# A change to a kernel

A Trainium2 kernel in Tile. Each change is traced through the code before it is run; then its result is given, and at the end why.

## The inputs

From the reference program:

~~~python
D_MODEL = 1024
BATCH = 1
SEQ = 2048
DEPTH = 1
MIX_WIDTH = D_MODEL
RWKV_WIDTH = MIX_WIDTH // 2
RWKV_HEAD_DIM = 64
RWKV_HEADS = RWKV_WIDTH // RWKV_HEAD_DIM
RWKV_DECAY_LORA = 64
RWKV_AAA_LORA = 64
RWKV_GATE_LORA = 128
RWKV_GN_EPS = 64e-5
GLA_WIDTH = MIX_WIDTH - RWKV_WIDTH
GLA_HEADS = 4
GLA_DV = GLA_WIDTH // GLA_HEADS
GLA_DK = GLA_DV // 2
GLA_KEY_WIDTH = GLA_HEADS * GLA_DK
GLA_GATE_LORA = 16
GLA_GATE_TEMP = 16.0
GLA_CHUNK = 64
CONV_WIDTH = 3
PLE_DIM = 256
D_FF = -(-8 * D_MODEL // (3 * 256)) * 256
NORM_EPS = 1e-6
RWKV_SPLITS = (RWKV_WIDTH, 2 * RWKV_WIDTH, 3 * RWKV_WIDTH,
               3 * RWKV_WIDTH + 2 * RWKV_DECAY_LORA,
               3 * RWKV_WIDTH + 2 * RWKV_DECAY_LORA + RWKV_AAA_LORA)
RWKV_IN_WIDTH = RWKV_SPLITS[-1] + RWKV_GATE_LORA
GLA_SPLITS = (2 * GLA_KEY_WIDTH + GLA_WIDTH, 2 * GLA_KEY_WIDTH + 2 * GLA_WIDTH)
GLA_IN_WIDTH = GLA_SPLITS[-1] + 2 * GLA_GATE_LORA
IN_WIDTH = RWKV_IN_WIDTH + GLA_IN_WIDTH
~~~

The reference program's inputs, by name, type and shape:

~~~text
x: float32 [1, 2048, 1024]
p: float32 [1, 1, 2048, 256]
norm_mix_pre: float32 [1, 1024]
norm_mix_post: float32 [1, 1024]
norm_ffn_pre: float32 [1, 1024]
norm_ffn_post: float32 [1, 1024]
norm_ple: float32 [1, 1024]
w_in: float32 [1, 1024, 3424]
rwkv_mu: float32 [1, 1856]
rwkv_w0: float32 [1, 2, 512]
rwkv_w_up: float32 [1, 2, 64, 512]
rwkv_a0: float32 [1, 512]
rwkv_a_up: float32 [1, 64, 512]
rwkv_g_up: float32 [1, 128, 512]
rwkv_k_k: float32 [1, 512]
rwkv_k_a: float32 [1, 512]
rwkv_r_k: float32 [1, 8, 64]
rwkv_ln_w: float32 [1, 512]
rwkv_ln_b: float32 [1, 512]
gla_conv: float32 [1, 3, 1, 1024]
gla_a_up: float32 [1, 2, 16, 256]
gla_a_b: float32 [1, 2, 256]
gla_norm: float32 [1, 128]
w_out: float32 [1, 1024, 1024]
ffn_gate: float32 [1, 1024, 2816]
ffn_up: float32 [1, 1024, 2816]
ffn_down: float32 [1, 2816, 1024]
ple_proj: float32 [1, 256, 1024]
ple_gate: float32 [1, 1024, 1024]
ple_gate_b: float32 [1, 1024]
~~~

## The kernel

This version passes the check below. Parts that the changes do not touch are left out, as marked.

~~~python
from contextlib import ExitStack
import concourse.bass as bass
import concourse.tile as tile
from concourse import mybir
from concourse.masks import make_identity
F32 = mybir.dt.float32
F32R = mybir.dt.float32r
U8 = mybir.dt.uint8
BF16 = mybir.dt.bfloat16
AF = mybir.ActivationFunctionType
ALU = mybir.AluOpType
PSUM = bass.MemoryType.PSUM
DRAM = bass.MemoryType.DRAM
T = 2048
D = 1024
KT = 8
NQ = 4
TQ = 512
XW = TQ + 2
NFT = 27
DFF = 2816
NFF = DFF // 128
KAPPA = 0.6065306597126334
EPS = 1e-6
GN_EPS = 64e-5
FT_W, FT_AL, FT_G = 0, 1, 2
def ft_rkv(i, p):
    return 3 + 4 * i + p
FT_Q, FT_K, FT_V, FT_GG = 15, 17, 19, 23
PV_MU = 0
PV_W0 = 15
PV_A0 = 23
PV_KK = 27
PV_KA = 31
PV_RK = 35
PV_LNW = 39
PV_LNB = 43
PV_CONV = 47
PV_AB = 71
PV_GN = 75
NPV = 76
class K:
    hp = 400
    order = "h p0 h p1 h p2 h p3".split(), "h h p0 h h p1 p2 p3".split()
def mm3(nc, out, ah, al, bh, bl, start, stop, **kw):
    nc.tensor.matmul(out, ah, bh, start=start, stop=False, **kw)
    nc.tensor.matmul(out, ah, bl, start=False, stop=False, **kw)
    nc.tensor.matmul(out, al, bh, start=False, stop=stop, **kw)
def setup(ctx, tc, k):
    nc = tc.nc
    c = ctx.enter_context(tc.tile_pool(name="const", bufs=1))
    k.const = c
    k.ident = c.tile([128, 128], F32, name="ident")
    make_identity(nc, k.ident)
    k.pv = c.tile([128, NPV], F32, name="pv")
    nc.sync.dma_start(k.pv, k.a["pv"])
    k.dT = c.tile([128, 4, 2, 32], F32, name="dT")
def col(k, i, n=1):
    return k.pv[:, i:i + n]
def phase_a(ctx, tc, k):
    nc = tc.nc
    V, S, G = nc.vector, nc.scalar, nc.gpsimd
    pool = lambda name, bufs=1, **kw: ctx.enter_context(tc.tile_pool(name=name, bufs=bufs, **kw))
# ... lines 64 to 70 left out
    ps = pool("psa", 3, space=PSUM)
# ... lines 72 to 74 left out
    mu1 = c.tile([128, 15], F32, name="mu1")
    V.tensor_scalar(mu1, col(k, PV_MU, 15), -1.0, 1.0, op0=ALU.mult, op1=ALU.add)
    muh = c.tile([128, 15], F32, name="muh")
    V.tensor_scalar(muh, col(k, PV_MU, 15), 0.5, None, op0=ALU.mult)
    w0h = c.tile([128, 8], F32, name="w0h")
    V.tensor_scalar(w0h, col(k, PV_W0, 8), 0.5, None, op0=ALU.mult)
    a0h = c.tile([128, 4], F32, name="a0h")
    V.tensor_scalar(a0h, col(k, PV_A0, 4), -0.5, None, op0=ALU.mult)
    kks = c.tile([128, 4], F32, name="kks")
    V.tensor_scalar(kks, col(k, PV_KK, 4), 0.7071067811865476, None, op0=ALU.mult)
    ka1 = c.tile([128, 4], F32, name="ka1")
    V.tensor_scalar(ka1, col(k, PV_KA, 4), -0.5, 1.0, op0=ALU.mult, op1=ALU.add)
    kah = c.tile([128, 4], F32, name="kah")
    V.tensor_scalar(kah, col(k, PV_KA, 4), -0.5, None, op0=ALU.mult)
    bo = c.tile([128, 128], F32, name="bo")
# ... lines 90 to 92 left out
    m64 = [c.tile([128, TQ], BF16, name=f"m64_{d}") for d in range(2)]
# ... lines 94 to 97 left out
    m128 = c.tile([128, TQ], BF16, name="m128")
# ... lines 99 to 102 left out
    sg16 = c.tile([128, 1], F32, name="sg16")
    V.memset(sg16[0:64], 0.0625)
    V.memset(sg16[64:128], -0.0625)
    nmix = c.tile([128, D], F32, name="nmix")
    nc.sync.dma_start(nmix, a["norm_mix_pre"].to_broadcast([128, D]))
    wup = c.tile([128, 512], F32, name="wup")
    nc.sync.dma_start(wup, a["w_up"])
    aup = c.tile([96, 512], F32, name="aup")
    nc.sync.dma_start(aup, a["a_up"])
    gup = c.tile([128, 512], F32, name="gup")
    nc.sync.dma_start(gup, a["g_up"])
    msk = c.tile([128, 8, 128], U8, name="msk")
    mf = pp.tile([128, TQ], F32, tag="u", bufs=2, name="mf")[:, :128]
    mg = pp.tile([128, TQ], F32, tag="u", bufs=2, name="mg")[:, :128]
    LV = [64, 32, 16, 8, 4, 2, 1]
    V.tensor_copy(msk[:, 7, :], k.ident)
    prev = None
    for li, n in enumerate([128] + LV):
# ... lines 121 to 126 left out
        if li > 0:
            d = pp.tile([128, TQ], F32, tag="s", bufs=2, name="mdiff")[:, :128]
# ... lines 129 to 131 left out
    kz = [c.tile([128, TQ], F32, name=f"kz{li}") for li in range(7)]
    for li in range(7):
        G.memset(kz[li], 0.0)
    SF = c.tile([64, 4, 128], F32, name="SF")
    V.memset(SF, 0.0)
    def weights(ft):
        wr = wp.tile([128, KT, 128], F32, tag="wr", name="wr")
        nc.sync.dma_start(wr, a["w_in"][ft])
        wh = wp.tile([128, KT, 128], F32R, tag="wh", name="wh")
        S.copy(wh, wr)
        wl = wp.tile([128, KT, 128], F32R, tag="wl", name="wl")
        G.tensor_sub(wl, wr, wh.bitcast(F32))
        return wh, wl
    def make_xn(q):
        t0 = q * TQ
        xh = xp.tile([128, KT, XW], F32R, tag="xh", bufs=k.xbufs, name="xh")
        xl = xp.tile([128, KT, XW], F32R, tag="xl", bufs=k.xbufs, name="xl")
        for i in range(5):
            n = 128 if i < 4 else 2
            xt = xp.tile([128, D], F32, tag="xt", bufs=2, name="xt")
# ... lines 152 to 160 left out
            st = xp.tile([128, 2], F32, tag="st", bufs=4, name="st")
            jk = zp.tile([128, D], BF16, tag="z", bufs=3, name="jk")
# ... lines 163 to 166 left out
            if i < 4:
                for g in range(2):
                    pt = ps.tile([128, 512], F32, tag="psz", name="pt")
# ... lines 170 to 175 left out
            else:
                pt = ps.tile([128, 512], F32, tag="psz", name="pt")
# ... lines 178 to 184 left out
    NB = [(0, 258), (258, 256)]
    def zmat(ft, x, tag="z", bufs=3):
        wh, wl = weights(ft)
        xh, xl = x
        z = zp.tile([128, XW], F32, tag=tag, bufs=bufs, name="z")
        for c0, n in NB:
            pz = ps.tile([128, 512], F32, tag="psz", name="pz")
            for j in range(KT):
                mm3(nc, pz[:, :n], wh[:, j], wl[:, j], xh[:, j, c0:c0 + n], xl[:, j, c0:c0 + n], j == 0, j == KT - 1)
            S.copy(z[:, c0:c0 + n], pz[:, :n])
        return z
    def mixed(z, i, out):
        s = pp.tile([128, TQ], F32, tag="s", bufs=2, name="s")
        G.tensor_add(s, z[:, 0:TQ], z[:, 2:TQ + 2])
        V.tensor_scalar(out, z[:, 1:TQ + 1], mu1[:, i:i + 1], None, op0=ALU.mult)
        V.scalar_tensor_tensor(out, s, muh[:, i:i + 1], out, op0=ALU.mult, op1=ALU.add)
        return out
    def tokmajor(f, dst, pool, tag):
        pt = pool.tile([128, 512], F32, tag=tag, name="pt")
        for j in range(4):
            nc.tensor.transpose(pt[:, 128 * j:128 * j + 128], f[:, 128 * j:128 * j + 128], k.ident)
        S.copy(dst, pt)
    def lora(q, x):
        tw = lp.tile([128, TQ], F32, tag="tw", name="tw")
        mixed(zmat(FT_W, x), 0, tw)
        S.activation(tw, tw, AF.Tanh)
        al = lp.tile([128, TQ], F32, tag="al", name="al")
        mixed(zmat(FT_AL, x), 1, al)
        sg = lp.tile([128, TQ], F32, tag="sg", name="sg")
        mixed(zmat(FT_G, x), 2, sg)
        S.activation(sg, sg, AF.Tanh, scale=0.5)
        V.tensor_scalar(sg, sg, 0.5, 0.5, op0=ALU.mult, op1=ALU.add)
        return tw, al, sg
    def rwkv_pair(q, p, x, lo):
# ... lines 219 to 221 left out
        t = lambda tag, bufs=1: pp.tile([128, TQ], F32, tag=tag, bufs=bufs, name=tag)
        cs = slice(p * 128, p * 128 + 128)
# ... lines 224 to 227 left out
        pg = ps2.tile([128, 512], F32, tag="ps2", name="pg")
# ... lines 229 to 239 left out
        pa = ps2.tile([128, 512], F32, tag="ps2", name="pa")
        nc.tensor.matmul(pa, aup[0:64, cs], al[0:64], start=True, stop=True)
        ta = t("ta")
        S.activation(ta, pa, AF.Tanh, bias=a0h[:, p:p + 1], scale=-0.5)
        sq = t("sq")
        S.activation(sq, kr, AF.Square, scale=col(k, PV_KK + p))
        pss = ps2.tile([128, 512], F32, tag="ps2", name="pss")
# ... lines 247 to 249 left out
        S.activation(sq, sq, AF.Exp, scale=-0.5)
# ... lines 251 to 261 left out
        V.scalar_tensor_tensor(rk[h0], r[h0], rks[h0], P1[h0], op0=ALU.mult, op1=ALU.mult)
        V.scalar_tensor_tensor(rk[h1], r[h1], rks[h1], P0[h1], op0=ALU.mult, op1=ALU.mult)
        pb = ps2.tile([128, 512], F32, tag="ps2", name="pb")
# ... lines 265 to 268 left out
        ch = lambda ap: ap.rearrange("p (c t) -> p c t", t=64)
        for d in range(2):
            pu = ps2.tile([128, 512], F32, tag="ps2", name="pu")
# ... lines 272 to 279 left out
            E = pp.tile([128, 8, 65], F32, tag="E", bufs=2, name="E")
# ... lines 281 to 285 left out
            st = pp.tile([128, 8, 2, 64], F32, tag="st", bufs=3, name="st")
# ... lines 287 to 289 left out
            st = pp.tile([128, 8, 2, 64], F32, tag="st", bufs=3, name="st")
# ... lines 291 to 293 left out
    def conv(z, i, out, eng):
        t = gp.tile([128, TQ], F32, tag="cv", bufs=1, name="cv")
        w = lambda j: col(k, PV_CONV + 8 * j + i)
        S.activation(t, z[:, 1:TQ + 1], AF.Identity, scale=w(1))
        V.scalar_tensor_tensor(t, z[:, 0:TQ], w(0), t, op0=ALU.mult, op1=ALU.add)
        V.scalar_tensor_tensor(t, z[:, 2:TQ + 2], w(2), t, op0=ALU.mult, op1=ALU.add)
        s = gp.tile([128, TQ], F32, tag="cs", bufs=2, name="cs")
        S.activation(s, t, AF.Tanh, scale=0.5)
        V.scalar_tensor_tensor(out, s, 1.0, t, op0=ALU.add, op1=ALU.mult)
    def gla(q, x, al):
        ts_ = slice(q * TQ, q * TQ + TQ)
        t = lambda tag, bufs=1, n=TQ: gp.tile([128, n], F32, tag=tag, bufs=bufs, name=tag)
        for i in range(2):
            ab = gp.tile([128, 2, TQ], F32, tag="ab", name="ab")
            bx = gp.tile([128, 2, TQ], F32, tag="bx", name="bx")
            for hh in range(2):
                h = 2 * i + hh
                pg = ps3.tile([128, 512], F32, tag="ps3", name="pgl")
# ... lines 312 to 345 left out
    def gla_head(q, h, b, q2, k2, vt):
        t = lambda tag, bufs=1: gp.tile([128, TQ], F32, tag=tag, bufs=bufs, name=tag)
        F_, B_ = slice(0, 64), slice(64, 128)
# ... lines 349 to 351 left out
        S.activation(qh, b, AF.Exp, scale=sg16)
# ... lines 353 to 357 left out
        S.activation(kh, kh, AF.Exp, scale=0.0625)
# ... lines 359 to 364 left out
        for li in (7, 0, 1, 2, 3, 4, 5, 6):
            pl = ps3.tile([128, 512], F32, tag="ps3", name="pl")
            if li == 7:
                lhs, rhs = k2, q2
            else:
# ... lines 370 to 376 left out
                G.tensor_sub(fv[:, :, n:2 * n], bv[:, :, n:2 * n], mid)
                S.activation(f, f, AF.Exp, scale=0.0625)
                rhs = t("qq", 2)
                G.tensor_mul(rhs, f, q2)
# ... lines 381 to 385 left out
            for j in range(4):
                js = slice(128 * j, 128 * j + 128)
                nc.tensor.matmul(pl[:, js], lhs[:, js], rhs[:, js], start=True, stop=True)
            mk = msk[:, li, :].unsqueeze(1).to_broadcast([128, 4, 128])
            if li == 7:
                V.tensor_tensor(w4(sc), w4(pl), mk7, op=ALU.mult)
            else:
                V.copy_predicated(w4(sc), mk, w4(pl))
        po = ps3.tile([128, 512], F32, tag="ps3", name="po")
        pi = ps3.tile([128, 512], F32, tag="ps3", name="pi")
        for j in range(4):
            js = slice(128 * j, 128 * j + 128)
            nc.tensor.matmul(pi[:, js], kt[:, js], vt[:, js], start=True, stop=True)
        ib = t("ot", 1)
        S.copy(ib[B_], pi[B_])
        nc.sync.dma_start(k.d["ib"][h, :, 4 * q:4 * q + 4], w4(ib)[B_])
        for j in range(4):
            js = slice(128 * j, 128 * j + 128)
            nc.tensor.matmul(po[:, js], sc[:, js], vt[:, js], start=True, stop=False)
            nc.tensor.matmul(po[:, js], qh[F_, js], SF[:, h, :], start=False, stop=True)
            V.scalar_tensor_tensor(SF[:, h, :], SF[:, h, :], k.dec[F_, h, 4 * q + j:4 * q + j + 1], pi[F_, js], op0=ALU.mult, op1=ALU.add)
        ot = t("ot", 1)
        S.activation(ot, po, AF.Copy, scale=1.0 / 64.0)
        nc.sync.dma_start(k.d["o"][q * TQ:q * TQ + TQ, 128 * h:128 * h + 128].rearrange("(j p) f -> p j f", p=128), w4(ot))
    mk7 = k.ident.unsqueeze(1).to_broadcast([128, 4, 128])
    x = make_xn(0)
    for q in range(NQ):
        lo = lora(q, x)
        gg = gla(q, x, lo[1])
        for ev in k.order[q == NQ - 1]:
            if ev[0] == "h":
                next(gg, None)
            elif ev[0] == "p":
                pr = rwkv_pair(q, int(ev[1]), x, lo)
                next(pr)
                if ev[1] == "3" and q + 1 < NQ:
                    xn = make_xn(q + 1)
                next(pr, None)
        if q + 1 < NQ:
            x = xn
def phase_b(ctx, tc, k):
    nc = tc.nc
    V, S, G = nc.vector, nc.scalar, nc.gpsimd
    pool = lambda name, bufs=1, **kw: ctx.enter_context(tc.tile_pool(name=name, bufs=bufs, **kw))
# ... lines 430 to 432 left out
    np_ = pool("nb", 1)
    sp = pool("sb", 2)
    yp = pool("yb", 1)
    ps = pool("psc", 3, space=PSUM)
    psq = pool("psq", 1, space=PSUM)
    psg = pool("psg", 2, space=PSUM)
    psf = pool("psf", 1, space=PSUM)
    mask = []
    for d in range(2):
        m = c.tile([128, 2, 64], F32, name=f"gm{d}")
        V.memset(m, 1.0)
        sgn = 1 if d == 0 else -1
        for hh in range(2):
            for b, op in ((0, ALU.is_gt), (1, ALU.is_ge)):
                v = m[64 * hh:64 * hh + 64, b, :]
                G.affine_select(v, v, pattern=[[sgn, 64]], compare_op=op, fill=0.0, base=0, channel_multiplier=-sgn)
        mask.append(m)
    k.sbt = c.tile([128, 4, 128], F32, name="sbt")
    i64 = c.tile([128, 64], F32, name="i64")
    V.tensor_copy(i64[0:64], k.ident[0:64, 0:64])
    V.tensor_copy(i64[64:128], k.ident[64:128, 64:128])
    NW = 2
    wpi = []
    for i in range(NW):
        w = c.tile([128, 2, 4, 128], F32, name=f"wpi{i}")
        V.memset(w, 0.0)
        V.tensor_copy(w[64:128, 0, :, 64:128], i64[64:128].unsqueeze(1).to_broadcast([64, 4, 64]))
        V.tensor_copy(w[0:64, 1, :, 0:64], i64[0:64].unsqueeze(1).to_broadcast([64, 4, 64]))
        wpi.append(w)
    ubd = [c.tile([128, 16, 128], F32, name=f"ubd{i}") for i in range(2)]
    for u in ubd:
        G.memset(u, 0.0)
    HR = [slice(0, 64), slice(64, 128)]
    adt = []
    for i in range(2):
        ad = c.tile([128, 4, 2, 64], F32, name=f"ad{i}")
        for h in range(2):
            V.tensor_copy(ad[HR[h], :, h, :], i64[HR[h]].unsqueeze(1).to_broadcast([64, 4, 64]))
        adt.append(ad)
    wi = ai = 0
    rows = lambda h, b: slice(64 * h + 32 * b, 64 * h + 32 * b + 32)
    cA, cJ = (2, 3), (0, 5)
    orders = (range(4), range(3, -1, -1))
    def grams(p, d):
        lst = np_.tile([128, 32, 32], F32, tag="lst", name="lst")
        X = {}
        for gi in orders[d]:
            cs = slice(8 * gi, 8 * gi + 8)
            ar = ip.tile([128, 8, 2, 64], F32, tag="ar", name="ar")
            nc.sync.dma_start(ar, k.d["ar"][p, d, :, cs])
            bk = ip.tile([128, 8, 2, 64], F32, tag="bk", name="bk")
            nc.sync.dma_start(bk, k.d["bk"][p, d, :, cs])
            x = xp.tile([128, 8, 6, 64], F32, tag="x", name="x")
            X[gi] = x
            for c4 in range(2):
                sl = slice(4 * c4, 4 * c4 + 4)
                for h in range(2):
                    pg = psg.tile([128, 4, 2, 64], F32, tag="psg", name="pg")
                    for j in range(4):
                        nc.tensor.matmul(pg[:, j], bk[HR[h], 4 * c4 + j], ar[HR[h], 4 * c4 + j], start=True, stop=True)
                    o = x[:, sl, 2:0:-1, :] if h == 0 else x[:, sl, 3:5, :]
                    V.tensor_tensor(o, pg, mask[d].unsqueeze(1).to_broadcast([128, 4, 2, 64]), op=ALU.mult)
                pt = psg.tile([128, 4, 2, 64], F32, tag="psg", name="pt")
                for j in range(4):
                    nc.tensor.transpose(pt[:, j], bk[:, 4 * c4 + j], k.ident)
                for h in range(2):
                    S.copy(x[:, sl, cJ[h], :], pt[:, :, h, :])
            for h in range(2):
                for b in range(2):
                    S.copy(lst[rows(h, b), cs, :], x[rows(h, b), :, cA[h], 32 * b:32 * b + 32])
        return X, lst
    def inverse(p, d, X, lst):
        L = np_.tile([128, 32, 32], F32, tag="L", name="L")
        V.transpose(L, lst.rearrange("p c t -> p t c"))
        U = np_.tile([128, 32, 32], F32, tag="U", name="U")
        V.tensor_copy(U, L)
        tmp = np_.tile([128, 256], F32, tag="tmp", name="tmp")
        E = k.sube
        for s in range(1, 31):
            n = 31 - s
            tv = tmp[:, :n * s].rearrange("p (t u) -> p t u", u=s)
            if d == 0:
                lc, ur, uo = L[:, s + 1:32, s:s + 1], U[:, s:s + 1, 0:s], U[:, s + 1:32, 0:s]
            else:
                q = 31 - s
                lc, ur, uo = L[:, 0:q, q:q + 1], U[:, q:q + 1, q + 1:32], U[:, 0:q, q + 1:32]
            E.tensor_tensor(tv, lc.to_broadcast([128, n, s]), ur.to_broadcast([128, n, s]), op=ALU.mult)
            E.tensor_tensor(uo, uo, tv, op=ALU.add)
        V.memset(U.rearrange("p t s -> p (t s)")[:, 0:1024:33], 1.0)
        return U
    def inverse2(p, d, X, U):
        f, g = (0, 1) if d == 0 else (1, 0)
        ut = np_.tile([128, 32, 32], F32, tag="ut", name="ut")
        V.transpose(ut.rearrange("p c t -> p t c"), U)
        un = np_.tile([128, 32, 32], F32, tag="L", name="un")
        V.transpose(un.rearrange("p c s -> p s c"), U.rearrange("p t s -> p s t"))
        qs = np_.tile([128, 32, 32], F32, tag="U", name="qs")
        for half in range(2):
            hs = slice(16 * half, 16 * half + 16)
            pq = psq.tile([128, 16, 32], F32, tag="psq", name="pq")
            for cc in range(16):
                ch = 16 * half + cc
                for h in range(2):
                    nc.tensor.matmul(pq[rows(h, g), cc], X[ch // 8][rows(h, f), ch % 8, cA[h], 32 * g:32 * g + 32], un[rows(h, f), ch], start=True, stop=True)
            for h in range(2):
                S.copy(qs[rows(h, g), hs], pq[rows(h, g)])
        return ut, qs
    def inverse3(d, half, ut, qs):
        f, g = (0, 1) if d == 0 else (1, 0)
        c0 = 16 * (half ^ d)
        hs = slice(c0, c0 + 16)
        ub = ubd[half]
        pq = psq.tile([128, 16, 32], F32, tag="psq", name="pq2")
        for cc in range(16):
            for h in range(2):
                nc.tensor.matmul(pq[rows(h, f), cc], qs[rows(h, g), c0 + cc], ut[rows(h, g), c0 + cc], start=True, stop=True)
        for h in range(2):
            for b in range(2):
                S.copy(ub[rows(h, b), :, 64 * h + 32 * b:64 * h + 32 * b + 32], ut[rows(h, b), hs])
            S.copy(ub[rows(h, f), :, 64 * h + 32 * g:64 * h + 32 * g + 32], pq[rows(h, f)])
            G.memset(ub[rows(h, g), :, 64 * h + 32 * f:64 * h + 32 * f + 32], 0.0)
    def vgroup(p, cs):
        sv = sp.tile([128, 2, 8, 64], F32, tag="sv", bufs=3, name="sv")
        nc.sync.dma_start(sv[64:128, 0], k.d["v"][2 * p, :, cs])
        nc.sync.dma_start(sv[0:64, 1], k.d["v"][2 * p + 1, :, cs])
        return sv
    def chain(p, d, X, yacc, hook, fill):
        nonlocal wi, ai
        order = list(orders[d])
        gs = lambda gi: slice(8 * gi, 8 * gi + 8)
        SV = {order[0]: vgroup(p, gs(order[0]))}
        first = 0 if d == 0 else 7
        for h in range(2):
            V.memset(SV[order[0]][HR[h], h, first], 0.0)
        for n, gi in enumerate(order):
            cs = gs(gi)
            x = X[gi]
            ub = ubd[n // 2]
            if n == 2:
                hook()
            if n < 3:
                SV[order[n + 1]] = vgroup(p, gs(order[n + 1]))
            for h in range(2):
                nc.sync.dma_start(x[HR[h], :, cA[h], :], k.d["ar"][p, d, HR[h], cs, 0, :])
            pf = [psf.tile([128, 8, 64], F32, tag=f"pf{h}", name="pf") for h in range(2)]
            for c4 in (range(2) if d == 0 else range(1, -1, -1)):
                ad = adt[ai % 2]
                ai += 1
                for h in range(2):
                    nc.sync.dma_start(ad[HR[h], :, 1 - h, :], k.d["ar"][p, d, HR[h], 8 * gi + 4 * c4:8 * gi + 4 * c4 + 4, 1, :])
                pt = ps.tile([128, 4, 128], F32, tag="ps", name="pt1")
                for j in range(4):
                    nc.tensor.transpose(pt[:, j], x[:, 4 * c4 + j, 2:4, :], k.ident)
                t1 = sp.tile([128, 4, 128], F32, tag="t1", name="t1")
                S.copy(t1, pt)
                pw = ps.tile([128, 4, 128], F32, tag="ps", name="pw")
                for j in range(4):
                    nc.tensor.matmul(pw[:, j], ub[:, 8 * (gi % 2) + 4 * c4 + j], t1[:, j], start=True, stop=True)
                w = wpi[wi % NW]
                wi += 1
                for h in range(2):
                    S.copy(w[HR[h], h], pw[HR[h]])
                H = []
                for h in range(2):
                    ph = ps.tile([128, 4, 128], F32, tag="ps", name="ph")
                    for j in range(4):
                        nc.tensor.matmul(ph[:, j], w[:, h, j], x[:, 4 * c4 + j, 4 * h:4 * h + 2, :], start=True, stop=True)
                    Ht = sp.tile([128, 4, 128], F32, tag=f"H{h}", name="Ht")
                    V.tensor_tensor(Ht[HR[h]], ph[HR[h]], ad[HR[h]].rearrange("p c b t -> p c (b t)"), op=ALU.add)
                    S.copy(Ht[HR[1 - h]], ph[HR[1 - h]])
                    H.append(Ht)
                for j in (range(4) if d == 0 else range(3, -1, -1)):
                    ch = 8 * gi + 4 * c4 + j
                    nx = ch + 1 if d == 0 else ch - 1
                    with tc.high_priority(k.hp):
                        for h in range(2):
                            nc.tensor.matmul(pf[h][:, 4 * c4 + j], H[h][:, j], SV[gi][:, h, ch % 8], start=True, stop=True)
                            if 0 <= nx < 32:
                                dc = k.dT[HR[h], p, d, ch:ch + 1]
                                if h == 0:
                                    V.tensor_scalar(SV[nx // 8][HR[h], h, nx % 8], pf[h][HR[h], 4 * c4 + j], dc, None, op0=ALU.mult)
                                else:
                                    S.activation(SV[nx // 8][HR[h], h, nx % 8], pf[h][HR[h], 4 * c4 + j], AF.Copy, scale=dc)
            for h in range(2):
                r = HR[1 - h]
                if d == 0:
                    S.copy(yacc[r, cs], pf[h][r])
                else:
                    V.tensor_tensor(yacc[r, cs], yacc[r, cs], pf[h][r], op=ALU.add)
            if d == 1:
                if todo:
                    todo.pop()()
                todo.append(groupnorm(p, gi, yacc))
            if fill:
                fill.pop(0)()
    def groupnorm(p, gi, yacc):
        cs = slice(8 * gi, 8 * gi + 8)
        y = yacc[:, cs]
        st = yp.tile([128, 8, 3], F32, tag="gst", bufs=2, name="gst")
        V.tensor_reduce(st[:, :, 0], y, axis=mybir.AxisListType.X, op=ALU.add)
        V.tensor_scalar(st[:, :, 0], st[:, :, 0], 1.0 / 64, None, op0=ALU.mult)
        V.tensor_tensor(y, y, st[:, :, 0:1].to_broadcast([128, 8, 64]), op=ALU.subtract)
        sq = psq.tile([128, 8, 64], F32, tag="psq", name="sq")
        S.activation(sq, y, AF.Square)
        V.tensor_reduce(st[:, :, 1], sq, axis=mybir.AxisListType.X, op=ALU.add)
        V.tensor_scalar(st[:, :, 1], st[:, :, 1], 1.0 / 64, GN_EPS, op0=ALU.mult, op1=ALU.add)
        G.tensor_tensor(st[:, :, 2], st[:, :, 1], k.mhalf.to_broadcast([128, 8]), op=ALU.pow)
        rs = st[:, :, 2:3].to_broadcast([128, 8, 64])
        if p % 2 == 0:
            V.tensor_tensor(y, y, rs, op=ALU.mult)
            nc.sync.dma_start(k.d["yn"][p // 2, :, cs], y)
            return lambda: None
        pp = p // 2
        yn = yp.tile([128, 8, 2, 64], F32, tag="yn", bufs=1, name="yn")
        nc.sync.dma_start(yn[:, :, 0], k.d["yn"][pp, :, cs])
        V.tensor_tensor(yn[:, :, 1], y, rs, op=ALU.mult)
        c0 = 512 * gi
        bg = []
        for h in range(2):
            bv = ip.tile([128, 512], F32, tag="bvl", name="bvl")
            gg = ip.tile([128, 512], F32, tag="ggl", name="ggl")
            for u in range(2):
                hd = 4 * pp + 2 * u + h
                nc.sync.dma_start(bv[HR[u]], k.d["bv"][64 * hd:64 * hd + 64, c0:c0 + 512])
                nc.sync.dma_start(gg[HR[u]], k.d["g"][64 * hd:64 * hd + 64, c0:c0 + 512])
            bg.append((bv, gg))
        return lambda: features(pp, yn, bg, c0)
    def features(pp, yn, bg, c0):
        v4 = lambda ap: ap.rearrange("p (j t) -> p j t", t=64)
        for b in range(2):
            pt = ps.tile([128, 4, 2, 64], F32, tag="ps", name="pty")
            for j in range(4):
                nc.tensor.transpose(pt[:, j], yn[:, 4 * b + j], k.ident)
            for h in range(2):
                v = v4(bg[h][0][:, 256 * b:256 * b + 256])
                V.scalar_tensor_tensor(v, pt[:, :, 1 - h, :], col(k, PV_LNW + 2 * pp + h), v, op0=ALU.mult, op1=ALU.add)
        for h in range(2):
            bv, gg = bg[h]
            V.scalar_tensor_tensor(bv, bv, col(k, PV_LNB + 2 * pp + h), gg, op0=ALU.add, op1=ALU.mult)
            nc.sync.dma_start(k.d["y"][2 * pp + h, :, c0:c0 + 512], bv)
    units = [(p, d) for p in range(4) for d in range(2)]
    todo = []
    gr = [grams(*units[0]), grams(*units[1])]
    fill = gla_tail(k, yp, ip, psq)
    for _ in range(4):
        fill.pop(0)()
    uq = inverse2(*units[0], gr[0][0], inverse(*units[0], *gr[0]))
    inverse3(0, 0, *uq)
    inverse3(0, 1, *uq)
    for i, (p, d) in enumerate(units):
        X = gr[i][0]
        more = i + 1 < len(units)
        if more:
            U = inverse(*units[i + 1], *gr[i + 1])
        if d == 0:
            yacc = yp.tile([128, 32, 64], F32, tag="yacc", name="yacc")
        def hook():
            nonlocal uq
            if more:
                uq = inverse2(*units[i + 1], gr[i + 1][0], U)
                inverse3(units[i + 1][1], 0, *uq)
        chain(p, d, X, yacc, hook, fill)
        if more:
            inverse3(units[i + 1][1], 1, *uq)
        if todo:
            todo.pop()()
        if i + 2 < len(units):
            gr.append(grams(*units[i + 2]))
def gla_tail(k, yp, ip, ps):
    nc = k.nc
    V, S, G = nc.vector, nc.scalar, nc.gpsimd
    B_ = slice(64, 128)
    state = [None] * 4
    def step(q, h):
        qi = yp.tile([128, 2, 512], F32, tag="yn", name="qi")
        nc.sync.dma_start(qi[B_, 0], k.d["qb"][h, :, q * TQ:q * TQ + TQ])
        nc.sync.dma_start(qi[B_, 1].rearrange("p (j f) -> p j f", j=4), k.d["ib"][h, :, 4 * q:4 * q + 4])
        o = ip.tile([128, 4, 128], F32, tag="bvl", name="ol")
        nc.sync.dma_start(o, k.d["o"][q * TQ:q * TQ + TQ, 128 * h:128 * h + 128].rearrange("(j p) f -> p j f", p=128))
        sg = ip.tile([128, 512], F32, tag="ggl", name="sgl")
        nc.sync.dma_start(sg, k.d["sg"][128 * h:128 * h + 128, q * TQ:q * TQ + TQ])
        po = ps.tile([128, 4, 128], F32, tag="psq", name="po")
        s = k.sbt[B_, h]
        if q == NQ - 1:
            V.memset(s, 0.0)
        for j in range(3, -1, -1):
            js = slice(128 * j, 128 * j + 128)
            nc.tensor.matmul(po[:, j], qi[B_, 0, js], s, start=True, stop=True)
            V.scalar_tensor_tensor(s, s, k.dec[B_, h, 4 * q + j:4 * q + j + 1], qi[B_, 1, js], op0=ALU.mult, op1=ALU.add)
        V.scalar_tensor_tensor(o, po, 1.0 / 64, o, op0=ALU.mult, op1=ALU.add)
        st = yp.tile([128, 8], F32, tag="stt", bufs=2, name="stt")
        for j in range(4):
            S.activation(po[:, j], o[:, j], AF.Square, accum_out=st[:, j:j + 1])
        V.tensor_scalar(st[:, 0:4], st[:, 0:4], 1.0 / 128, EPS, op0=ALU.mult, op1=ALU.add)
        G.tensor_tensor(st[:, 4:8], st[:, 0:4], k.mhalf.to_broadcast([128, 4]), op=ALU.pow)
        V.tensor_tensor(o, o, st[:, 4:8].unsqueeze(2).to_broadcast([128, 4, 128]), op=ALU.mult)
        def late():
            pt = ps.tile([128, 4, 128], F32, tag="psq", name="pto")
            for j in range(4):
                nc.tensor.transpose(pt[:, j], o[:, j], k.ident)
            V.scalar_tensor_tensor(sg, pt.rearrange("p j t -> p (j t)"), k.gnh, sg, op0=ALU.mult, op1=ALU.mult)
            nc.sync.dma_start(k.d["y"][4 + h, :, q * TQ:q * TQ + TQ], sg)
        return late
    lag = []
    def run(q, h):
        if q is not None:
            lag.append(step(q, h))
        if len(lag) > (q is not None):
            lag.pop(0)()
    seq = [(q, h) for q in range(NQ - 1, -1, -1) for h in range(4)] + [(None, None)]
    return [(lambda a: lambda: run(*a))(a) for a in seq]
def split(k, nc, pool, src, shape, tag, raw_tag, bufs=None, raw_bufs=None, lo=None):
    raw = pool.tile(shape, F32, tag=raw_tag, bufs=raw_bufs, name="raw")
    nc.sync.dma_start(raw, src)
    hi = pool.tile(shape, F32R, tag=tag + "h", bufs=bufs, name="whi")
    nc.scalar.copy(hi, raw)
    l = pool.tile(shape, F32R, tag=tag + "l", bufs=bufs, name="wlo")
    (lo or nc.gpsimd).tensor_sub(l, raw, hi.bitcast(F32))
    return hi, l
def rms_scale(k, nc, pool, src, n, tag):
    S, V, G = nc.scalar, nc.vector, nc.gpsimd
    st = pool.tile([128, 4], F32, tag=tag, bufs=4, name="rst")
    jk = pool.tile([128, 1024], BF16, tag="jk", bufs=1, name="jk")
    for i, s in enumerate(src):
        S.activation(jk[:, :s.shape[-1]], s, AF.Square, accum_out=st[:, i:i + 1])
    if len(src) == 2:
        V.tensor_add(st[:, 0:1], st[:, 0:1], st[:, 1:2])
    V.tensor_scalar(st[:, 2:3], st[:, 0:1], 1.0 / n, EPS, op0=ALU.mult, op1=ALU.add)
    G.tensor_tensor(st[:, 3:4], st[:, 2:3], k.mhalf, op=ALU.pow)
    return st[:, 3:4]
def transposed_split(k, nc, ps, src, kts, hi, lo, sl):
    for g in range(0, kts, 4):
        n = min(4, kts - g)
        pt = ps.tile([128, 512], F32, tag="pst", bufs=2, name="ptr")
        for j in range(n):
            nc.tensor.transpose(pt[:, 128 * j:128 * j + 128], src[:, 128 * (g + j):128 * (g + j) + 128], k.ident)
        pv = pt[:, :128 * n].rearrange("p (j t) -> p j t", t=128)
        nc.scalar.copy(hi[:, g:g + n, sl], pv)
        nc.vector.tensor_sub(lo[:, g:g + n, sl], pv, hi[:, g:g + n, sl].bitcast(F32))
def hnorm(k, nc, pool, ps, h, nffn, hh, hl, sl):
    r = rms_scale(k, nc, pool, [h], D, "hst")
    hn = pool.tile([128, D], F32, tag="hn", bufs=1, name="hn")
    nc.vector.scalar_tensor_tensor(hn, h, r, nffn, op0=ALU.mult, op1=ALU.mult)
    transposed_split(k, nc, ps, hn, KT, hh, hl, sl)
TB = 1024
def phase_c(ctx, tc, k):
    nc = tc.nc
    V, S, G = nc.vector, nc.scalar, nc.gpsimd
    a = k.a
    big = ctx.enter_context(tc.tile_pool(name="big", bufs=1))
    cp = ctx.enter_context(tc.tile_pool(name="cc", bufs=1))
    bc = lambda pool, n: (lambda t: (nc.sync.dma_start(t, a[n].to_broadcast([128, D])), t)[1])(pool.tile([128, D], F32, name=n))
    nffn = bc(cp, "norm_ffn_pre")
    def big_pair():
        return [big.tile([128, KT, TB], F32R, tag=t, name=t) for t in ("bh", "bl")]
    hT = big_pair()
    ps = ctx.enter_context(tc.tile_pool(name="psC", bufs=4, space=PSUM))
    def rows_split(src, n, hi, lo, stage, eng):
        for j in range(n):
            raw = stage()
            nc.sync.dma_start(raw, src[j])
            S.copy(hi[:, j], raw)
            eng.tensor_sub(lo[:, j], raw, hi[:, j].bitcast(F32))
    with ExitStack() as c2:
        w = c2.enter_context(tc.tile_pool(name="wo", bufs=1))
        p = c2.enter_context(tc.tile_pool(name="c1", bufs=2))
        npost = bc(w, "norm_mix_post")
        woh = w.tile([128, KT, D], F32R, name="woh")
        wol = w.tile([128, KT, D], F32R, name="wol")
        rows_split(a["w_out"], KT, woh, wol, lambda: p.tile([128, D], F32, tag="xr", bufs=3, name="wraw"), V)
        late = None
        for i in range(T // 128):
            t0 = 128 * i
            yr = p.tile([128, KT, 128], F32, tag="yr", bufs=3, name="yr")
            nc.sync.dma_start(yr, k.d["y"][:, :, t0:t0 + 128].rearrange("k p t -> p k t"))
            yh = p.tile([128, KT, 128], F32R, tag="yh", name="yh")
            S.copy(yh, yr)
            yl = p.tile([128, KT, 128], F32R, tag="yl", name="yl")
            G.tensor_sub(yl, yr, yh.bitcast(F32))
            pyo = [ps.tile([128, 512], F32, tag="ps", name="pyo") for _ in range(2)]
# ... lines 813 to 818 left out
            h = p.tile([128, D], F32, tag="h", name="h")
            x = p.tile([128, D], F32, tag="xr", bufs=3, name="xr")
# ... lines 821 to 830 left out
    with ExitStack() as c2:
        wp = c2.enter_context(tc.tile_pool(name="wf", bufs=3))
        hp = c2.enter_context(tc.tile_pool(name="hf", bufs=4))
        ap = c2.enter_context(tc.tile_pool(name="af", bufs=1))
        p = c2.enter_context(tc.tile_pool(name="c2", bufs=2))
        npost = bc(ap, "norm_ffn_post")
        nt = TB // 128
        GF = 2
        NG = NFF // GF
        def gate_up(fg, hT):
            hid = []
            for f in range(GF * fg, GF * fg + GF):
                gh, gl = split(k, nc, wp, a["ffn_gate"][f], [128, KT, 128], "w", "wr")
                uh, ul = split(k, nc, wp, a["ffn_up"][f], [128, KT, 128], "w", "wr")
                hh = hp.tile([128, TB], F32R, tag="hh", name="hh")
                hl = hp.tile([128, TB], F32R, tag="hl", name="hl")
                for b in range(TB // 512):
                    bs = slice(512 * b, 512 * b + 512)
                    pg = ps.tile([128, 512], F32, tag="ps", name="pg")
                    for j in range(KT):
                        mm3(nc, pg, gh[:, j], gl[:, j], hT[0][:, j, bs], hT[1][:, j, bs], j == 0, j == KT - 1)
                    pu = ps.tile([128, 512], F32, tag="ps", name="pu")
                    for j in range(KT):
                        mm3(nc, pu, uh[:, j], ul[:, j], hT[0][:, j, bs], hT[1][:, j, bs], j == 0, j == KT - 1)
                    sl = p.tile([128, 512], F32, tag="sl", name="sl")
# ... lines 856 to 861 left out
        def down(fg, hid, acc):
            wd = [split(k, nc, wp, a["ffn_down"][f], [128, D], "d", "wr", bufs=2) for f in range(GF * fg, GF * fg + GF)]
            for i in range(nt):
                is_ = slice(128 * i, 128 * i + 128)
                for c in range(2):
                    cs = slice(512 * c, 512 * c + 512)
                    pd = ps.tile([128, 512], F32, tag="psd", bufs=2, name="pd")
# ... lines 869 to 874 left out
        def close(blk, acc):
            for i in range(nt):
                t0 = blk * TB + 128 * i
                h = p.tile([128, D], F32, tag="h", bufs=1, name="h")
                nc.sync.dma_start(h, k.d["h"][t0:t0 + 128])
                r = rms_scale(k, nc, p, [acc[:, i]], D, "fst")
                o = p.tile([128, D], F32, tag="hn", bufs=1, name="o")
                V.scalar_tensor_tensor(o, acc[:, i], r, npost, op0=ALU.mult, op1=ALU.mult)
                V.tensor_add(o, o, h)
                nc.sync.dma_start(k.d["h2"][t0:t0 + 128], o)
        for blk in range(T // TB):
            acc = ap.tile([128, nt, D], F32, tag="acc", name="acc")
# ... lines 887 to 894 left out
            if blk == 0:
                for i in range(nt):
                    t0 = TB + 128 * i
                    h = p.tile([128, D], F32, tag="h", bufs=1, name="h")
                    nc.sync.dma_start(h, k.d["h"][t0:t0 + 128])
                    hnorm(k, nc, p, ps, h, nffn, hT[0], hT[1], slice(128 * i, 128 * i + 128))
            else:
                rows_split(a["ple_gate"], KT, hT[0], hT[1], lambda: wp.tile([128, D], F32, tag="wr", name="wraw"), G)
# ... lines 903 to 905 left out
    with ExitStack() as c2:
        w = c2.enter_context(tc.tile_pool(name="wl", bufs=1))
        p = c2.enter_context(tc.tile_pool(name="c3", bufs=2))
# ... lines 909 to 911 left out
        wph = w.tile([128, 2, D], F32R, name="wph")
        wpl = w.tile([128, 2, D], F32R, name="wpl")
        rows_split(a["ple_proj"], 2, wph, wpl, lambda: p.tile([128, D], F32, tag="wraw", bufs=2, name="wraw"), G)
        def load(i):
            t0 = 128 * i
            h = p.tile([128, D], F32, tag="h", bufs=4, name="h")
            nc.sync.dma_start(h, k.d["h2"][t0:t0 + 128])
            pe = p.tile([128, 256], F32, tag="pe", name="pe")
            nc.sync.dma_start(pe, a["p"][t0:t0 + 128])
            hh = p.tile([128, KT, 128], F32R, tag="hh", bufs=3, name="hh")
            hl = p.tile([128, KT, 128], F32R, tag="hl", bufs=3, name="hl")
            transposed_split(k, nc, ps, h, KT, hh, hl, slice(0, 128))
            eh = p.tile([128, 2, 128], F32R, tag="eh", bufs=3, name="eh")
            el = p.tile([128, 2, 128], F32R, tag="el", bufs=3, name="el")
            transposed_split(k, nc, ps, pe, 2, eh, el, slice(0, 128))
            return h, hh, hl, eh, el
        nx = load(0)
        for i in range(T // 128):
# ... lines 930 to 933 left out
            ge = p.tile([128, D], F32, tag="ge", name="ge")
            for c in range(2):
                cs = slice(512 * c, 512 * c + 512)
                pg = ps.tile([128, 512], F32, tag="ps", name="pg")
                for j in range(KT):
                    mm3(nc, pg, hh[:, j], hl[:, j], wgh[:, j, cs], wgl[:, j, cs], j == 0, j == KT - 1)
                pe_ = ps.tile([128, 512], F32, tag="psd", bufs=2, name="pe_")
# ... lines 941 to 949 left out
def consts(tc, k):
    nc = k.nc = tc.nc
    k.mhalf = k.const.tile([128, 1], F32, name="mhalf")
    nc.vector.memset(k.mhalf, -0.5)
    k.one = k.const.tile([128, 1], F32, name="one")
    nc.vector.memset(k.one, 1.0)
    k.gnh = k.const.tile([128, 1], F32, name="gnh")
    nc.vector.tensor_scalar(k.gnh, col(k, PV_GN), 0.5, None, op0=ALU.mult)
    k.dec = k.const.tile([128, 4, 16], F32, name="dec")
DR = {
# ... lines 960 to 962 left out
def host_layout(I):
    import numpy as np
    f = lambda n: np.asarray(I[n])[0]
    A = {}
# ... lines 967 to 1004 left out
def body(tc, k):
    with ExitStack() as ctx:
        setup(ctx, tc, k)
        consts(tc, k)
        dp = ctx.enter_context(tc.tile_pool(name="dram", bufs=1, space=DRAM))
        k.d = {n: dp.tile(list(s), F32, name="d_" + n) for n, s in DR.items()}
# ... lines 1011 to 1017 left out
def kernel(**inputs):
# ... lines 1019 to 1021 left out
    A = host_layout(inputs)
    nc = _bacc.Bacc("TRN2", target_bir_lowering=False, num_devices=1)
    k = K()
    k.a = {n: nc.dram_tensor("in_" + n, v.shape, mybir.dt.from_np(v.dtype), kind="ExternalInput").ap() for n, v in A.items()}
    k.out = nc.dram_tensor("out_0", (T, D), F32, kind="ExternalOutput").ap()
# ... lines 1027 to 1031 left out
~~~

## The check

Each version is built for the chip and then run in the instruction-level simulator with its race detector on. The run must end, and the outputs must be finite and agree with the reference within bounds. A version can fail by a data race, a semaphore race, a deadlock, NaN or inf, wrong values, a read of memory that it has not written, or a refusal by the build. The simulator fills memory that was never written with NaN and refuses most reads of bytes that still belong to an earlier tile. Tile gives a tile its slot at its first write; tiles of one tag take their slots in the order in which the code first writes them, while other ready work may be reordered; a deadlock over slots is found when the kernel is built.

## Change 1, to the kernel above

~~~diff
--- before.py
+++ after.py
@@ -476,6 +476,7 @@
     def grams(p, d):
         lst = np_.tile([128, 32, 32], F32, tag="lst", name="lst")
         X = {}
+        yield X, lst
         for gi in orders[d]:
             cs = slice(8 * gi, 8 * gi + 8)
             ar = ip.tile([128, 8, 2, 64], F32, tag="ar", name="ar")
@@ -500,7 +501,7 @@
             for h in range(2):
                 for b in range(2):
                     S.copy(lst[rows(h, b), cs, :], x[rows(h, b), :, cA[h], 32 * b:32 * b + 32])
-        return X, lst
+            yield
     def inverse(p, d, X, lst):
         L = np_.tile([128, 32, 32], F32, tag="L", name="L")
         V.transpose(L, lst.rearrange("p c t -> p t c"))
@@ -556,73 +557,80 @@
         nc.sync.dma_start(sv[64:128, 0], k.d["v"][2 * p, :, cs])
         nc.sync.dma_start(sv[0:64, 1], k.d["v"][2 * p + 1, :, cs])
         return sv
-    def chain(p, d, X, yacc, hook, fill):
+    class Unit:
+        pass
+    gs = lambda gi: slice(8 * gi, 8 * gi + 8)
+    def prod(u, s):
         nonlocal wi, ai
-        order = list(orders[d])
-        gs = lambda gi: slice(8 * gi, 8 * gi + 8)
-        SV = {order[0]: vgroup(p, gs(order[0]))}
-        first = 0 if d == 0 else 7
+        p, d = u.p, u.d
+        n, gi = s // 2, u.order[s // 2]
+        c4 = (s % 2) ^ d
+        x = u.X[gi]
+        ub = ubd[n // 2]
+        if s % 2 == 0:
+            u.SV[gi] = vgroup(p, gs(gi))
+            if n == 0:
+                for h in range(2):
+                    V.memset(u.SV[gi][HR[h], h, 7 * d], 0.0)
+            for h in range(2):
+                nc.sync.dma_start(x[HR[h], :, cA[h], :], k.d["ar"][p, d, HR[h], gs(gi), 0, :])
+        ad = adt[ai % 2]
+        ai += 1
         for h in range(2):
-            V.memset(SV[order[0]][HR[h], h, first], 0.0)
-        for n, gi in enumerate(order):
-            cs = gs(gi)
-            x = X[gi]
-            ub = ubd[n // 2]
-            if n == 2:
-                hook()
-            if n < 3:
-                SV[order[n + 1]] = vgroup(p, gs(order[n + 1]))
-            for h in range(2):
-                nc.sync.dma_start(x[HR[h], :, cA[h], :], k.d["ar"][p, d, HR[h], cs, 0, :])
-            pf = [psf.tile([128, 8, 64], F32, tag=f"pf{h}", name="pf") for h in range(2)]
-            for c4 in (range(2) if d == 0 else range(1, -1, -1)):
-                ad = adt[ai % 2]
-                ai += 1
+            nc.sync.dma_start(ad[HR[h], :, 1 - h, :], k.d["ar"][p, d, HR[h], 8 * gi + 4 * c4:8 * gi + 4 * c4 + 4, 1, :])
+        pt = ps.tile([128, 4, 128], F32, tag="ps", name="pt1")
+        for j in range(4):
+            nc.tensor.transpose(pt[:, j], x[:, 4 * c4 + j, 2:4, :], k.ident)
+        t1 = sp.tile([128, 4, 128], F32, tag="t1", name="t1")
+        S.copy(t1, pt)
+        pw = ps.tile([128, 4, 128], F32, tag="ps", name="pw")
+        for j in range(4):
+            nc.tensor.matmul(pw[:, j], ub[:, 8 * (gi % 2) + 4 * c4 + j], t1[:, j], start=True, stop=True)
+        w = wpi[wi % NW]
+        wi += 1
+        for h in range(2):
+            S.copy(w[HR[h], h], pw[HR[h]])
+        u.H[s] = []
+        for h in range(2):
+            ph = ps.tile([128, 4, 128], F32, tag="ps", name="ph")
+            for j in range(4):
+                nc.tensor.matmul(ph[:, j], w[:, h, j], x[:, 4 * c4 + j, 4 * h:4 * h + 2, :], start=True, stop=True)
+            Ht = sp.tile([128, 4, 128], F32, tag=f"H{h}", name="Ht")
+            V.tensor_tensor(Ht[HR[h]], ph[HR[h]], ad[HR[h]].rearrange("p c b t -> p c (b t)"), op=ALU.add)
+            S.copy(Ht[HR[1 - h]], ph[HR[1 - h]])
+            u.H[s].append(Ht)
+    def fin(u, s):
+        p, d, SV = u.p, u.d, u.SV
+        gi = u.order[s // 2]
+        cs = gs(gi)
+        c4 = (s % 2) ^ d
+        if s % 2 == 0:
+            u.pf = [psf.tile([128, 8, 64], F32, tag=f"pf{h}", name="pf") for h in range(2)]
+        pf, H = u.pf, u.H.pop(s)
+        with tc.high_priority(k.hp):
+            for j in (range(4) if d == 0 else range(3, -1, -1)):
+                ch = 8 * gi + 4 * c4 + j
+                nx = ch + 1 if d == 0 else ch - 1
                 for h in range(2):
-                    nc.sync.dma_start(ad[HR[h], :, 1 - h, :], k.d["ar"][p, d, HR[h], 8 * gi + 4 * c4:8 * gi + 4 * c4 + 4, 1, :])
-                pt = ps.tile([128, 4, 128], F32, tag="ps", name="pt1")
-                for j in range(4):
-                    nc.tensor.transpose(pt[:, j], x[:, 4 * c4 + j, 2:4, :], k.ident)
-                t1 = sp.tile([128, 4, 128], F32, tag="t1", name="t1")
-                S.copy(t1, pt)
-                pw = ps.tile([128, 4, 128], F32, tag="ps", name="pw")
-                for j in range(4):
-                    nc.tensor.matmul(pw[:, j], ub[:, 8 * (gi % 2) + 4 * c4 + j], t1[:, j], start=True, stop=True)
-                w = wpi[wi % NW]
-                wi += 1
+                    nc.tensor.matmul(pf[h][:, 4 * c4 + j], H[h][:, j], SV[gi][:, h, ch % 8], start=True, stop=True)
+                    if 0 <= nx < 32:
+                        dc = k.dT[HR[h], p, d, ch:ch + 1]
+                        if h == 0:
+                            V.tensor_scalar(SV[nx // 8][HR[h], h, nx % 8], pf[h][HR[h], 4 * c4 + j], dc, None, op0=ALU.mult)
+                        else:
+                            S.activation(SV[nx // 8][HR[h], h, nx % 8], pf[h][HR[h], 4 * c4 + j], AF.Copy, scale=dc)
+            if s % 2 == 1:
                 for h in range(2):
-                    S.copy(w[HR[h], h], pw[HR[h]])
-                H = []
-                for h in range(2):
-                    ph = ps.tile([128, 4, 128], F32, tag="ps", name="ph")
-                    for j in range(4):
-                        nc.tensor.matmul(ph[:, j], w[:, h, j], x[:, 4 * c4 + j, 4 * h:4 * h + 2, :], start=True, stop=True)
-                    Ht = sp.tile([128, 4, 128], F32, tag=f"H{h}", name="Ht")
-                    V.tensor_tensor(Ht[HR[h]], ph[HR[h]], ad[HR[h]].rearrange("p c b t -> p c (b t)"), op=ALU.add)
-                    S.copy(Ht[HR[1 - h]], ph[HR[1 - h]])
-                    H.append(Ht)
-                for j in (range(4) if d == 0 else range(3, -1, -1)):
-                    ch = 8 * gi + 4 * c4 + j
-                    nx = ch + 1 if d == 0 else ch - 1
-                    with tc.high_priority(k.hp):
-                        for h in range(2):
-                            nc.tensor.matmul(pf[h][:, 4 * c4 + j], H[h][:, j], SV[gi][:, h, ch % 8], start=True, stop=True)
-                            if 0 <= nx < 32:
-                                dc = k.dT[HR[h], p, d, ch:ch + 1]
-                                if h == 0:
-                                    V.tensor_scalar(SV[nx // 8][HR[h], h, nx % 8], pf[h][HR[h], 4 * c4 + j], dc, None, op0=ALU.mult)
-                                else:
-                                    S.activation(SV[nx // 8][HR[h], h, nx % 8], pf[h][HR[h], 4 * c4 + j], AF.Copy, scale=dc)
-            for h in range(2):
-                r = HR[1 - h]
-                if d == 0:
-                    S.copy(yacc[r, cs], pf[h][r])
-                else:
-                    V.tensor_tensor(yacc[r, cs], yacc[r, cs], pf[h][r], op=ALU.add)
+                    r = HR[1 - h]
+                    if d == 0:
+                        S.copy(u.yacc[r, cs], pf[h][r])
+                    else:
+                        V.tensor_tensor(u.yacc[r, cs], u.yacc[r, cs], pf[h][r], op=ALU.add)
+        if s % 2 == 1:
             if d == 1:
                 if todo:
                     todo.pop()()
-                todo.append(groupnorm(p, gi, yacc))
+                todo.append(groupnorm(p, gi, u.yacc))
             if fill:
                 fill.pop(0)()
     def groupnorm(p, gi, yacc):
@@ -660,7 +668,7 @@
     def features(pp, yn, bg, c0):
         v4 = lambda ap: ap.rearrange("p (j t) -> p j t", t=64)
         for b in range(2):
-            pt = ps.tile([128, 4, 2, 64], F32, tag="ps", name="pty")
+            pt = psq.tile([128, 4, 2, 64], F32, tag="psq", name="pty")
             for j in range(4):
                 nc.tensor.transpose(pt[:, j], yn[:, 4 * b + j], k.ident)
             for h in range(2):
@@ -670,34 +678,59 @@
             bv, gg = bg[h]
             V.scalar_tensor_tensor(bv, bv, col(k, PV_LNB + 2 * pp + h), gg, op0=ALU.add, op1=ALU.mult)
             nc.sync.dma_start(k.d["y"][2 * pp + h, :, c0:c0 + 512], bv)
-    units = [(p, d) for p in range(4) for d in range(2)]
+    units = []
+    for p in range(4):
+        for d in range(2):
+            u = Unit()
+            u.p, u.d, u.order, u.SV, u.H = p, d, list(orders[d]), {}, {}
+            u.gr = grams(p, d)
+            units.append(u)
+    def gram(i):
+        u = units[i]
+        if not hasattr(u, "X"):
+            u.X, u.lst = next(u.gr)
+        next(u.gr)
+    def invert(i):
+        u = units[i]
+        u.U = inverse(u.p, u.d, u.X, u.lst)
     todo = []
-    gr = [grams(*units[0]), grams(*units[1])]
     fill = gla_tail(k, yp, ip, psq)
+    for i in range(2):
+        for _ in range(4):
+            gram(i)
+        if i == 0:
+            invert(0)
     for _ in range(4):
         fill.pop(0)()
-    uq = inverse2(*units[0], gr[0][0], inverse(*units[0], *gr[0]))
-    inverse3(0, 0, *uq)
-    inverse3(0, 1, *uq)
-    for i, (p, d) in enumerate(units):
-        X = gr[i][0]
-        more = i + 1 < len(units)
-        if more:
-            U = inverse(*units[i + 1], *gr[i + 1])
-        if d == 0:
-            yacc = yp.tile([128, 32, 64], F32, tag="yacc", name="yacc")
-        def hook():
-            nonlocal uq
-            if more:
-                uq = inverse2(*units[i + 1], gr[i + 1][0], U)
-                inverse3(units[i + 1][1], 0, *uq)
-        chain(p, d, X, yacc, hook, fill)
-        if more:
-            inverse3(units[i + 1][1], 1, *uq)
-        if todo:
-            todo.pop()()
-        if i + 2 < len(units):
-            gr.append(grams(*units[i + 2]))
+    u = units[0]
+    u.uq = inverse2(u.p, u.d, u.X, u.U)
+    inverse3(0, 0, *u.uq)
+    inverse3(0, 1, *u.uq)
+    invert(1)
+    steps = [(i, s) for i in range(len(units)) for s in range(8)]
+    for m in range(len(steps) + 1):
+        if m < len(steps):
+            i, s = steps[m]
+            u = units[i]
+            if s == 0:
+                u.yacc = yp.tile([128, 32, 64], F32, tag="yacc", name="yacc") if u.d == 0 else units[i - 1].yacc
+            prod(u, s)
+        if m > 0:
+            i, s = steps[m - 1]
+            u = units[i]
+            nu = units[i + 1] if i + 1 < len(units) else None
+            fin(u, s)
+            if nu and s == 3:
+                nu.uq = inverse2(nu.p, nu.d, nu.X, nu.U)
+                inverse3(nu.d, 0, *nu.uq)
+            if nu and s == 6:
+                inverse3(nu.d, 1, *nu.uq)
+            if s % 2 == 1 and i + 2 < len(units):
+                gram(i + 2)
+            if s == 7 and i + 2 < len(units):
+                invert(i + 2)
+    if todo:
+        todo.pop()()
 def gla_tail(k, yp, ip, ps):
     nc = k.nc
     V, S, G = nc.vector, nc.scalar, nc.gpsimd
~~~

### Trace

1. Hunks in diff order.
   - `grams` becomes a generator: it yields `X, lst` first, then yields after each group. It touches `lst`, `x`, `ar`, `bk` and `psg`.
   - `chain` is split into `prod(u, s)` (tags `sv`, `ps`, `t1`, `H0`/`H1`; buffers `adt`, `wpi`, `ubd`, and `x`) and `fin(u, s)` (tags `pf0`/`pf1`; `SV`, `yacc`, `todo`, `fill`).
   - `features` takes its transpose tile from `psq` instead of `ps`.
   - The driver runs `prod(m)` before `fin(m-1)` over 64 steps, with `gram`, `invert`, `inverse2` and `inverse3` placed by `s`. The closing `todo.pop()` is now after all units.

2. Names and generator counts. `gram(i)` finds no `X` on its first call, so `u.X, u.lst = next(u.gr)` takes the first yield, and the second `next` runs one group. Four calls run four groups and stop at the fourth in-loop `yield`, so no StopIteration arises. Units 0 and 1 get four calls before the steps. Unit i+2 gets calls at s = 1, 3, 5, 7 of unit i, then `invert(i + 2)` follows at s = 7. `nonlocal wi, ai` binds `wi = ai = 0`. `todo` and `fill` are assigned before the first `fin` runs. All names resolve.

3. Index check. In `prod`, `c4 = (s % 2) ^ d` gives 0, 1 for d=0 and 1, 0 for d=1, the old orders. `ubd[n // 2]` gives `ubd[0]` for s 0..3 and `ubd[1]` for s 4..7. For d=1, half 0 holds `c0 = 16`, and groups 3 and 2 index `8 * (gi % 2)` = 8 and 0, as before. The first memset column is `7 * d`, so 0 or 7, equal to `first`.

4. Is `SV` present when `fin` writes across a group border? Unit 0: m=2 runs `prod(u,2)`, which makes `SV[1]` and issues its DMAs; then `fin(u,1)` has ch=7, nx=8 and writes `SV[1][HR[h], h, 0]`. For d=1, m=10 makes `SV[2]`, then `fin(u1,1)` goes from ch=24 to nx=23 and writes column 7 of `SV[2]`. The last step has nx=32 or -1 and is skipped by `0 <= nx < 32`. Each matmul reads one column `SV[gi][:, h, ch % 8]`: one half comes from the `vgroup` DMA, the other from the previous chunk's scaling or the memset. At a unit border, m=8 makes unit 1's `SV[3]` while unit 0's `SV[3]` is still in use by `fin(u0,7)`. Two tiles are live against `bufs=3`.

5. `H` slots. The pool `sp` has 2 buffers. `prod(m)` writes H(m) while H(m-1) awaits `fin(m-1)`, which follows. H(m) reuses the slot of H(m-2), read by `fin(m-2)`, which was issued at trip m-1. At m=2, H(0) was consumed at m=1. The release never depends on the write that waits for it. Both halves of `Ht` are written, by the vector add on `HR[h]` and the scalar copy on `HR[1 - h]`, so no NaN columns reach `pf`.

6. `pf` slots, one each. `fin` allocates at even s; the earlier pair is last read by the `yacc` copies at odd s of the previous `fin`. Does the wider `high_priority` block let a later `pf` overtake? Tiles of one tag are first written in code order, and the older pair's reads are released by `yacc` work that needs only earlier work. At m=9, `fin(u1,0)` follows `fin(u0,7)`. No cycle.

7. `ubd` overwrites. `inverse3(nu.d, 0)` comes after `fin(u,3)`, at m=4 in unit 0, when `prod(u,3)`, the last reader of `ubd[0]`, is already traced; `prod(u,4)` reads `ubd[1]`. `inverse3(nu.d, 1)` runs after `fin(u,6)` at m=7, after `prod(u,7)`. Then m=8 reads `ubd[0]` for the next unit. Would placing it at s=6 catch `prod(u,7)` unread? The loop body has `prod(u, s)` first, so that read precedes the write in the trace, and the dependency tracking orders the pair.

8. `X` overwrite and early reads. `prod` writes DMA data into `x[HR[h], :, cA[h], :]`, destroying the blocks that `inverse2` and the `lst` copies read. For unit 0, `inverse2` precedes all steps. For unit 1, `inverse2` is at s=3 of unit 0, and its first `prod` is m=8. Later units repeat this.

   The new `x` tiles of unit i+2 group n are written at s=2n+1 of unit i, after `prod(u, 2n+1)`, the last reader of the old group n. Live count: (3-n) + 4 + (n+1) = 8, the same eight as units 0 and 1 held at the start in both versions. The pool's buffer count is in an unprinted line, but the demand does not grow.

9. The `np_` tags with one buffer. Old code traced both `grams` before either `inverse`; the new one puts `invert(0)` between, so `lst` of unit 1 waits only on an earlier read. `lst` of unit i+2 starts at s=1 of unit i, after `invert(i+1)`, which ran at s=7 of unit i-1 (or before the loop). `L`: `inverse`, then `un` at s=3, then `L` at s=7 after the last matmul on `un`. `U`: `qs` takes it at s=3 once `un` has read `U`; `qs` is last read by `inverse3(...,1)` at s=6, and the next `U` is written at s=7. `ut` follows the same pattern.

10. `yacc`. At m=16, `yp.tile` is called for unit 2 before `fin(u1,7)` still adds into unit 1's `yacc`. Does that lose the old tile? The slot is given at the first write, which is `S.copy` in `fin(u2,1)`, at m=18. By then `fin(u1,7)` and its `groupnorm` have traced every access to the old tile: even p ends with the `yn` DMA, odd p with `V.tensor_tensor(yn[:, :, 1], y, rs, ...)`. The deferred `features` reads `yn`, not `yacc`.

11. `psq` now serves `features`. It has one bank with users `pq`, `pq2`, `sq`, `po`, `pto` and `pty`. Each is written and read inside one call before another is made: in `features`, each `pt` is consumed by two vector operations before the next b. The shape [128,4,2,64] fp32 is 2048 bytes, one bank. The bank total is still 3+1+2+2 = 8. The Trainium skill limits a VectorE instruction to one tensor input from PSUM; here only `pt` is in PSUM and `v` is in SBUF.

12. The later `todo`. The last closure of unit 3 (p=1) formerly ran after its chain; now it waits until the first odd `fin` of unit 5, holding `yn`, two `bvl` and two `ggl`. Does anything need those slots in between? `fill` has 17 entries: 4 before the loop, 12 in units 0..2, the seventeenth at unit 3's first odd step, so it is empty. Unit 4 has d=0 and no `groupnorm`. Unit 5 pops before appending, and even p makes no `bvl`. Unit 7's last closure runs at the final `if todo`. During unit 3, the pop, groupnorm, fill order matches the old one. No slot wait is added.

13. Weighing. No fault was found. The riskiest new access is `fin(m-1)` writing the next group's `SV` and reading H(m-1) after `prod(m)` has claimed new slots; `prod(u, s)` preceding `fin(u, s)` in the loop, with two H slots and three `sv` slots, closes it. The second riskiest is `yacc`, closed by the slot being given at first write. What remains open is the unprinted buffer counts, whose demand does not rise. The forecast is that the version passes.

Verdict before the run: it passes the check (chance of passing: 88 in 100).

### Result

The version passed the check.

## Why change 1 passed

A near version read memory that it had not written, or went out of bounds:

~~~text
RuntimeError: Attempt to read data for sbuf tensor lst_12773 (id: 1560) accessed memory that's potentially conflicting with
  - lst_12059 (line 477, 
~~~

From that version to this one:

~~~diff
--- before.py
+++ after.py
@@ -691,4 +691,7 @@
             u.X, u.lst = next(u.gr)
         next(u.gr)
+    def invert(i):
+        u = units[i]
+        u.U = inverse(u.p, u.d, u.X, u.lst)
     todo = []
     fill = gla_tail(k, yp, ip, psq)
@@ -697,11 +700,12 @@
             gram(i)
         if i == 0:
-            u = units[0]
-            u.U = inverse(u.p, u.d, u.X, u.lst)
+            invert(0)
     for _ in range(4):
         fill.pop(0)()
+    u = units[0]
     u.uq = inverse2(u.p, u.d, u.X, u.U)
     inverse3(0, 0, *u.uq)
     inverse3(0, 1, *u.uq)
+    invert(1)
     steps = [(i, s) for i in range(len(units)) for s in range(8)]
     for m in range(len(steps) + 1):
@@ -709,13 +713,11 @@
             i, s = steps[m]
             u = units[i]
-            nu = units[i + 1] if i + 1 < len(units) else None
             if s == 0:
                 u.yacc = yp.tile([128, 32, 64], F32, tag="yacc", name="yacc") if u.d == 0 else units[i - 1].yacc
-                if nu:
-                    nu.U = inverse(nu.p, nu.d, nu.X, nu.lst)
             prod(u, s)
         if m > 0:
             i, s = steps[m - 1]
             u = units[i]
+            nu = units[i + 1] if i + 1 < len(units) else None
             fin(u, s)
             if nu and s == 3:
@@ -726,4 +728,6 @@
             if s % 2 == 1 and i + 2 < len(units):
                 gram(i + 2)
+            if s == 7 and i + 2 < len(units):
+                invert(i + 2)
     if todo:
         todo.pop()()
~~~

`inverse` reads all 32 chunks of `lst` in `V.transpose(L, lst.rearrange("p c t -> p t c"))`, while each `gram` call fills only 8. The change spreads the four calls for unit i+2 over s = 1, 3, 5, 7 of unit i, so the place of the inverse decides. Here `if s == 7 and i + 2 < len(units): invert(i + 2)` stands after `gram(i + 2)` in the same trip, so four groups are traced first.

The near version called `nu.U = inverse(nu.p, nu.d, nu.X, nu.lst)` at s == 0, ahead of `prod(u, s)`. At m = 8, u is unit 1 and nu is unit 2. Unit 2's groups 0, 1 and 2 were traced at m = 2, 4 and 6. Group 3 comes only in the later half of m = 8, after `fin` of unit 0's step 7. So chunks 24 to 31 of the new `lst` had no traced writer before the read. `np_ = pool("nb", 1)` gives `lst` one slot, so those bytes still belonged to an earlier `lst`. The message names two `lst` tiles; that they are units 2 and 1 is likely. The rule, from the check, is that most reads of bytes that still belong to an earlier tile are refused. Tile orders a read after writes already traced, and cannot order it after one traced later.

On a chip. No chip run of this version is shown, and a pass in the simulator leaves that open.

The trace in hindsight. The forecast was right. Step 2 decided it: calls at "s = 1, 3, 5, 7 of unit i, then `invert(i + 2)` follows at s = 7"; step 9 adds the `L`, `U` and `lst` slot order. The recounts hold: eight live `x` tiles, 17 `fill` entries, 3+1+2+2 = 8 banks, two live `sv` tiles against three. Step 13 ranks `SV` and H as riskiest, whereas the near version broke on `lst`, which step 2 had already closed. Step 8 rested on the unprinted buffer count of the `x` pool, using only that demand does not grow; the pass settles that the build found the space and no slot deadlock.

To carry over. When a producer is turned into a generator and spread over a software pipeline, count by trip number how many parts are traced before the reader of the whole buffer, including which half of the loop body each call stands in.
